# A change to a kernel

A Trainium2 kernel in raw Bass. Each change is traced through the code before it is run; then its result is given, and at the end why.

## The inputs

From the reference program:

~~~python
D_MODEL = 1024
BATCH = 1
SEQ = 512
DEPTH = 2
HEAD_DIM = 64
NSA_HEADS = 8
NSA_KV_HEADS = 2
NSA_GROUP = NSA_HEADS // NSA_KV_HEADS
SB_HEADS = 8
CMP_BLOCK = 32
CMP_STRIDE = 16
SLC_BLOCK = 64
SLC_TOPK = 16
WINDOW = 512
WIN_QBLOCK = 128
SLC_QCHUNK = 64
SB_QBLOCK = 128
D_FF = 2816
CONV_WIDTH = 3
ROPE_THETA = 10000.0
RMS_EPS = 1e-6
NEG_INF = -1e30
FORCE_BONUS = 1e4
NSA_WIDTH = NSA_HEADS * HEAD_DIM
KV_WIDTH = NSA_KV_HEADS * HEAD_DIM
SB_WIDTH = SB_HEADS * HEAD_DIM
IN_SPLITS = (NSA_WIDTH, 6 * KV_WIDTH, 3 * NSA_HEADS, 3 * SB_WIDTH, 2 * D_MODEL)
IN_WIDTH = sum(IN_SPLITS)
DEPTH_2 = 1
NA_HEADS = 8
NA_WIDTH = NA_HEADS * HEAD_DIM
NA_ROWS = 8
NA_COLS = 16
GRID_W = 64
DIL_PAIRS = ((128, 1), (512, 4), (2048, 16))
NB_GROUPS = len(DIL_PAIRS)
NB_HEADS_PER_GROUP = 4
NB_HEADS = NB_GROUPS * NB_HEADS_PER_GROUP
NB_WIDTH = NB_HEADS * HEAD_DIM
ALIBI_MAX_EXP = 8.0
LOCAL_QBLOCK = 64
N_IN = 3 * NA_WIDTH + 3 * NB_WIDTH + 2 * D_MODEL
NORM_EPS = 1e-6
def setup_inputs(seed=0):
    out = dict(first_inputs(seed))
    for name, value in second_inputs(seed + 1).items():
        if name != "x":
            out[name + "_2"] = value
    return out
def setup_inputs(seed=0):
    import zlib
    import numpy as np
    out = dict(_drawn_inputs(seed))
    spreads = {}
    factors = {'ck_pe': 28.492,
     'ck_b1': 48.519,
     'cv_pe': 4.859,
     'cv_b1': 7.888,
     'conv_b': 4.051,
     'g_post_ffn': 3.237,
     'ffn1_pre_g_2': 3.345,
     'ffn1_post_g_2': 4.931,
     'na_rpb_2': 2.773,
     'mix_post_g_2': 2.782,
     'ffn2_pre_g_2': 3.945,
     'ffn2_post_g_2': 5.8}
    for name, (base, spread) in spreads.items():
        noise = np.random.default_rng([zlib.crc32(name.encode()), seed]).standard_normal(out[name].shape)
        drawn = base * np.exp(spread * noise) if base else spread * noise
        out[name] = jnp.asarray(drawn.astype(out[name].dtype))
    for name, factor in factors.items():
        out[name] = (out[name] * factor).astype(out[name].dtype)
    return out
~~~

## The kernel

This version passes the check below. Parts that the changes do not touch are left out, as marked.

~~~python
import concourse.bass as bass
from concourse import mybir
from contextlib import ExitStack
import numpy as np
P = 128
T = 512
D = 1024
KT = D // P
TT = T // P
HD = 64
FF = 2816
FT = FF // P
# ... lines 13 to 29 left out
def _columns(parts):
    cols, at = {}, 0
# ... lines 32 to 42 left out
WIN = 2 * P
NA_KIND, NA_COL, NA_V = (0, 1, 1, 2), (0, 8, 24, 32), ((0, 1), (4, 5), (5, 6), (2, 3))
V_COL = (0, 16, 32, 48, 8, 24, 40)
BAND_KEY, BAND_V = (0, 64, 192, 256), ((0, 1), (4, 5), (5, 6), (2, 3))
# ... lines 47 to 61 left out
def shape_constants():
    c, c2 = np.zeros((P, CONST_N), np.float32), np.zeros((P, CONST2_N), np.float32)
    def put(name, a):
        to, (at, n) = (c, CONST_COLS[name]) if name in CONST_COLS else (c2, CONST2_COLS[name])
        to[:a.shape[0], at:at + n] = a
    r = np.arange(P)
    put("ident", np.eye(P))
    put("negtri", np.where(r[:, None] >= r[None, :], -1.0, 0.0))
# ... lines 70 to 94 left out
def build(nc, A, consts, consts2, toep, out):
# ... lines 96 to 99 left out
    ctx = ExitStack()
    with ctx:
        def sem(name):
            return ctx.enter_context(nc.semaphore(name))
# ... lines 104 to 110 stand in the diff
        strict_bf = keep("strict_bf", [P, P], bf16)
        zeros_bf = keep("zeros_bf", [P, P], bf16)
        sums = keep("sums", [P, CH, TT])
        halfsum = keep("halfsum", [P, TT])
        root1 = keep("root1", [P, TT])
        root2 = keep("root2", [P, TT])
        eps = keep("eps", [P, 1])
        warm = keep("warm", [P, 4])
        keep("gap_small", [P, 16])
        x = keep("x", [P, TT, D])
        raw = keep("raw", [P, 2, 2048])
        whi = keep("whi", [P, 2, 2048], f32r)
        with ExitStack() as same:
            wlo_sum = same.enter_context(nc.sbuf_tensor("wlo_sum", [P, 2, 2048], f32))
        wlo = keep("wlo", [P, 2, 2048], f32r)
        sq = keep("sq", [P, 2, T])
        acc = keep("acc", [P, T])
        tmp = keep("tmp", [P, 2, T])
        rs, tg, tu = sq, sq, tmp
        sE = (sq, tmp)
        def C(name):
# ... lines 132 to 137 stand in the diff
                self.stack.__enter__()
                return self
            def get(self, name, shape, dt=f32):
                return self.stack.enter_context(nc.sbuf_tensor(name, shape, dt))
            def __exit__(self, *a):
                self.stack.__exit__(*a)
        hh = keep("hh", [P, KT, T], f32r)
        with Region() as r:
            gp_d = r.get("gp_d", [P, D])
        hl = keep("hl", [P, KT, T], f32r)
        with Region() as r:
# ... lines 149 to 171 left out
            with Region() as q:
                onhi = q.get("onhi", [P, 4, T], f32r)
                onlo = q.get("onlo", [P, 4, T], f32r)
                with Region() as n:
                    nqT = n.get("nqT", [P, 4, T])
                    kT = n.get("kT", [P, 4, T])
                    nv = n.get("nv", [P, TT, 4 * HD])
                    cs = n.get("cs", [P, 32, NCMP])
                    kcT = n.get("kcT", [P, 2, NCMP])
                    vc = n.get("vc", [NCMP, 2, HD])
# ... lines 182 to 185 left out
                    with Region() as m:
                        kvA = m.get("kvA", [P, 2, T])
                        kvB = m.get("kvB", [P, 2, T])
                        w1 = m.get("w1", [P, 2, CMPL, HD])
                        w2 = m.get("w2", [P, HD])
                        hid = m.get("hid", [P, 2 * NCMP])
                    with Region() as m:
                        nP = m.get("nP", [P, 3, 2, T])
                        nPT = m.get("nPT", [P, 2, 2, T])
                        sv = m.get("sv", [P, TT, 8 * HD])
                        skT = m.get("skT", [P, 4, T])
                        sqT = m.get("sqT", [P, 4, T])
# ... lines 198 to 207 stand in the diff
                    ylo = n.get("ylo", [P, KT, T], f32r)
                    ga = n.get("ga", [P, T])
                    gb = n.get("gb", [P, T])
# ... lines 211 to 213 left out
        with Region() as r:
# ... lines 215 to 217 left out
            with Region() as q:
# ... lines 219 to 225 left out
                wsum = [[q.get(f"wsum_{name}{j}", [P, 3, 512], f32r) for name in ("hi", "lo")] for j in range(2)]
# ... lines 227 to 236 left out
            with Region() as q:
                cst2 = q.get("cst2", [P, CONST2_N])
                tab = q.get("tab", [P, 8, 8, BAND])
                with Region() as n:
                    bqT = n.get("bqT", [P, 3, 2, T])
                    bkT = n.get("bkT", [P, 3, 2, T])
                    with Region() as m:
                        bv0 = m.get("bv0", [P, 7, 4 * HD])
                        bv = m.get("bv", [P, 2, TT, 4 * HD])
# ... lines 246 to 256 left out
                with Region() as n:
                    av = n.get("av", [P, 7, 8 * HD])
# ... lines 259 to 282 left out
        def C2(name):
            at, n = CONST2_COLS[name]
            return cst2[:, at:at + n]
        pair = [ctx.enter_context(nc.psum_tensor(f"pair{i}", [P, 2, 512], f32)) for i in range(4)]
        bank = [pair[i // 2][:, i % 2, :] for i in range(8)]
# ... lines 288 to 294 left out
        SEMS = {}
        for name in """const_in const_rest const2_in table_in pos_in gp_in gp1_in gq_in zeros_set toep_zero toep_filled
            tables_t tables_copied ang_ready sin_done tables_ready negones_set
            tok_done sq0_done sq1_done half_set root1_done root2_done x_ready xg_ready turned hh_ready h_ready
# ... lines 299 to 305 stand in the diff
            bqk_act bqk_dve dtab_set dil_scores dil_biased dil_exp dil_scaled dil_transposed dil_copied dil_pv ob_copied ln_done lse_ready lseT_done lseT_ready mx_ready aexp_done
            hs_copied hs_set hs_hi hs_ready ws_set ws_hi raw_lo prod_done s1_done s2_done c22_done c_done silu_done mul_done a2_hi
            alpha_ready alpha_b alpha_used ob_hi ob_ready out_st""".split():
            SEMS[name] = sem(name)
        S = type("Named", (), SEMS)
        NSA = [step for t in range(4) for step in [(t, None, None)] + [(t, b, i) for b in range(2) for i in range(TT)]]
        NSA_SCORES = [k for k, step in enumerate(NSA) if step[1] is not None]
        NSA_AT = {k: a for a, k in enumerate(NSA_SCORES)}
        NK, NA_ = len(NSA), len(NSA_SCORES)
        SBN = 4 * TT
# ... lines 316 to 321 stand in the diff
        DIL_UNITS = [(DEPTH * VL + u // 2, u % 2) for u in range(34, 43)]
        NA_UNITS = [(DEPTH * VL + u // 2, u % 2) for u in range(43, 49)]
        def held(s0, i):
            return (2 * s0 + i) % 4
        def at_unit(v, s0, j):
            return v + (s0 + j) // 2, (s0 + j) % 2
        def spare(hi, lo):
            return [t.rearrange("p k c -> p (k c)") for t in (hi, lo)]
# ... lines 330 to 337 left out
        def quarters(u0, q):
            return (pair[u0 % 2], pair[1 - u0 % 2]) if q == 0 else (pair[2], pair[3])
# ... lines 340 to 351 left out
        def _(sp):
# ... lines 353 to 404 left out
            for l in range(DEPTH):
                for kv, name in enumerate(("ck", "cv")):
                    for d in range(2):
                        sp.dma_start(perows[:, 2 * l + kv, d * HD:(d + 1) * HD], A[name + "_pe"][l]).then_inc(S.table_in, 16)
                    sp.dma_start(cb1[kv * HD:(kv + 1) * HD, l:l + 1], A[name + "_b1"][l].rearrange("(p o) -> p o", o=1)).then_inc(S.table_in, 16)
# ... lines 410 to 414 left out
            for l in range(DEPTH):
# ... lines 416 to 425 left out
                for kv, name in enumerate(("ck", "cv")):
                    for d in range(2):
                        sp.dma_start(w1[d * HD:(d + 1) * HD, kv], A[name + "_w1"][l].rearrange("(p d) h -> d p h", d=HD)).then_inc(S.cmp_in, 16)
                    sp.dma_start(w2[kv * HD:(kv + 1) * HD, :], A[name + "_w2"][l]).then_inc(S.cmp_in, 16)
# ... lines 430 to 437 left out
                sp.wait_ge(S.so_lo, 4 * l + 4)
# ... lines 439 to 486 left out
        def _(pool):
            pool.memset(warm[:, 0:1], 0.0).then_inc(lo_ready, 2)
            def rest(v, s):
                pool.wait_ge(hi_ready, 2 * v + s + 1)
                pool.tensor_tensor(wlo[:, s, :], raw[:, s, :], whi[:, s, :].bitcast(f32), ALU.subtract).then_inc(lo_ready, 1)
# ... lines 492 to 497 left out
            def valued_rest(u):
                s = u % 2
                pool.wait_ge(hi_ready, u + 1)
                pool.tensor_tensor(wlo[:, s, 0:VN], raw[:, s, 0:VN], whi[:, s, 0:VN].bitcast(f32), ALU.subtract).then_inc(lo_ready, 1)
# ... lines 502 to 523 left out
            def sums_rest(u0, g):
                with pool.Fori(0, PAIRS) as i:
                    for q in range(2):
# ... lines 527 to 533 left out
                        pool.tensor_tensor(block_a(wlo, s, 1, 0), block_a(wlo_sum, s, 1, 0), block_a(whi, s, 1, 0).bitcast(f32),
                                           ALU.subtract).then_inc(lo_ready, 1)
            def spare_rest(u, to):
                hi, lo = to
                pool.wait_ge(hi_ready, u + 1)
                pool.tensor_tensor(lo, raw[:, u % 2, :], hi.bitcast(f32), ALU.subtract).then_inc(lo_ready, 1)
# ... lines 540 to 565 left out
        def _(act):
# ... lines 567 to 585 left out
            def post_root(v, s, b, i, s0):
# ... lines 587 to 594 left out
                act.activation(root1[:, i:i + 1], root1[:, i:i + 1], ACT.Exp, scale=-0.5).then_inc(S.root1_done, 1)
            def pre_root(m, i, first=False):
# ... lines 597 to 604 left out
                act.activation(root2[:, i:i + 1], root2[:, i:i + 1], ACT.Exp, scale=-0.5).then_inc(S.root2_done, 1)
# ... lines 606 to 693 left out
            with act.Fori(0, DEPTH) as l:
# ... lines 695 to 719 left out
                act.activation(nv[:, 0:2, :], pair[2][:, :, 0:2 * P], ACT.Copy).then_inc(S.v_ready, 1)
# ... lines 721 to 723 left out
                act.activation(gate[:, 2:4, :], pair[3][:, :, 2 * P:VG], ACT.Sigmoid).then_inc(S.gate_ready, 1)
# ... lines 725 to 729 left out
                def sb_qk(c, s):
                    tile(v0 + 3 + c, s, 0)
                    act.activation((sqT, skT)[c][:, 2 * s], bank[2 * s][:, :], ACT.Copy, scale=QSCALE if c == 0 else 1.0).then_inc(S.sqk_act, 1)
# ... lines 733 to 741 left out
                for g in range(2):
                    act.activation(kcT[(1 - g) * HD:(2 - g) * HD, 1], bank[4][g * HD:(g + 1) * HD, 0:NCMP], ACT.Copy)
# ... lines 744 to 746 left out
                act.activation(cs[:, :, :], cs[:, :, :], ACT.Exp).then_inc(S.cs_exp, 1)
                sb_qk(1, 1)
                def sb_v(s):
                    tile(v0 + 5, s, 0)
                    act.activation(sv[:, 0:2, s * 256:(s + 1) * 256], bank[7][:, :].rearrange("p (i c) -> p i c", i=2), ACT.Copy).then_inc(S.sqk_act, 1)
                def nsa_exp(a):
# ... lines 753 to 755 left out
                    for hf in range(2):
                        o = act.activation(nP[:, a % 3, hf, 0:w], nP[:, a % 3, hf, 0:w], ACT.Exp, scale=-1.0,
                                           bias=nstat[:, 0, 2 * a + hf:2 * a + hf + 1], accum_out=nstat[:, 1, 2 * a + hf:2 * a + hf + 1])
                    o.then_inc(S.nsa_exp, 1)
                def nsa_copy(k):
# ... lines 761 to 764 left out
                    act.activation(nPT[:, k % 2, :, 0:w], pair[2][:, :, 0:w], ACT.Copy).then_inc(S.nsa_copied, 1)
# ... lines 766 to 780 left out
                nsa_upper(3)
                act.preload_act_table_set("natural_log_exp_and_others")
                def sb_softplus(n):
                    w = sb_step(n)[2]
# ... lines 785 to 791 stand in the diff
                    act.drain()
                    act.activation(e, e, ACT.Ln, bias=1.0).then_inc(S.l_done, 1)
                sb_softplus(0)
                for n in range(SBN):
                    if n + 1 < SBN:
                        sb_softplus(n + 1)
                    if n == 7:
# ... lines 799 to 807 stand in the diff
                act.activation(ga[:, :], ga0[:, :], ACT.Sigmoid).then_inc(S.gates_set, 1)
                act.wait_ge(S.y_set, 8 * l + 1)
                tile(v0 + 6, 1, 0)
# ... lines 811 to 817 left out
                with act.Fori(0, FH) as i:
                    for s in range(2):
                        v = v0 + 16 + i
                        f = 2 * i + s
                        for mt, dst in ((0, tg), (1, tu)):
# ... lines 823 to 826 left out
                            at = 176 * l + f + FT * mt
                            act.activation(dst[:, 0], bank[2 * s + mt][:, :], ACT.Identity,
                                           bias=convc[:, bass.ds(at + 132, 1)], scale=convc[:, bass.ds(at + 88, 1)]).then_inc(S.aff_done, 1)
# ... lines 830 to 950 left out
            for u in range(9):
# ... lines 952 to 975 left out
                if u == 4:
                    act.wait_ge(S.bqk_dve, 3)
                    act.activation(bv0[0:HD, 4:7], bv0[HD:P, 0:3], ACT.Copy).then_inc(S.bqk_act, 1)
# ... lines 979 to 1009 left out
            for u, (v, s) in enumerate(NA_UNITS):
# ... lines 1011 to 1035 left out
                if u == 1:
                    act.wait_ge(S.mx_ready, 1)
                    act.activation(alp[:, :, :], alp[:, :, :], ACT.Exp).then_inc(S.aexp_done, 1)
# ... lines 1039 to 1064 left out
        def _(dve):
# ... lines 1066 to 1068 left out
            def lower(m, tiles, s0):
                for h, i in tiles:
                    dve.wait_ge(S.hh_ready, 8 * m + 2 * i + h + 1)
                    dve.tensor_tensor(hl[:, 4 * h:4 * h + 4, i * P:(i + 1) * P], bank[4 * h + held(s0, i)][:, :].rearrange("p (k c) -> p k c", k=4),
                                      hh[:, 4 * h:4 * h + 4, i * P:(i + 1) * P].bitcast(f32), ALU.subtract).then_inc(S.h_ready, 1)
            def by_tokens(s0, n, b, gp, scale=1.0, xg=None, gq=None, gp1=None, gp1_n=0):
# ... lines 1075 to 1091 left out
                dve.tensor_scalar(halfsum[:, :], sums[:, 0], 1.0 / D, EPS, ALU.mult, ALU.add).then_inc(S.half_set, 1)
# ... lines 1093 to 1123 left out
            def merged(v, s, yn, hi, lo, gab, first=None):
                for b, (vv, ss) in enumerate(((v, s), (v + s, 1 - s))):
                    tile(vv, ss, 1)
                    dve.wait_ge(S.gates_set, 2 * yn + b + 1)
                    at = first if first is not None and b == 0 else 2 * ss + 1
                    dve.tensor_tensor(tmp[:, b], bank[at][:, :], gab[b][:, :], ALU.mult).then_inc(dve_read, 1)
                dve.drain()
                dve.tensor_tensor(YSUM[:, :], tmp[:, 0], tmp[:, 1], ALU.add).then_inc(S.y_set, 1)
                dve.wait_ge(S.y2_hi, yn + 1)
                dve.tensor_tensor(lo, YSUM[:, :], hi.bitcast(f32), ALU.subtract).then_inc(S.y_ready, 1)
# ... lines 1134 to 1139 left out
            dve.memset(negones[:, :], -1.0).then_inc(S.negones_set, 1)
# ... lines 1141 to 1145 left out
            dve.tensor_scalar(ang[:, :], trr[:, :], C("invfreq"), None, ALU.mult)
            dve.drain()
            def rounded(turn):
                dve.tensor_scalar(trn[:, :], ang[:, :], 1.0 / TWO_PI, turn, ALU.mult, ALU.add)
                dve.drain()
                dve.tensor_scalar(trn[:, :], trn[:, :], ROUND, None, ALU.add)
                dve.drain()
                dve.tensor_scalar(trn[:, :], trn[:, :], ROUND, None, ALU.subtract)
            def reduced(dst, add):
                src = ang
                for part in TURN_PARTS:
                    dve.drain()
                    dve.scalar_tensor_tensor(dst[:, :], trn[:, :], -part, src[:, :], ALU.mult, ALU.add)
                    src = dst
                dve.drain()
                if add:
                    dve.tensor_scalar(dst[:, :], dst[:, :], add, None, ALU.add)
# ... lines 1163 to 1179 left out
                lower(0, ((0, i), (1, i)), 0)
            reduced(trr, 0.0)
            rounded(0.25)
            reduced(ang, TWO_PI / 4)
# ... lines 1184 to 1189 stand in the diff
            dve.drain().then_inc(S.tables_ready, 1)
            with dve.Fori(0, DEPTH) as l:
                v0 = l * VL
                base = lambda c, l=l: l * c
                rope = []
                def roped(v, s, mt, scale, out, last_read):
# ... lines 1196 to 1203 left out
                    dve.tensor_tensor(out, tmp[:, 0], tmp[:, 1], ALU.add).then_inc(S.rope_done, 1)
# ... lines 1205 to 1211 left out
                def with_pe(dst, src, kv, first):
                    pe_row = peT[:, bass.ds(2 * l + kv, 1), first:first + 16].broadcast_to([P, CMPL, 16])
                    return dve.tensor_tensor(dst.rearrange("p (n c) -> p n c", c=16), src.rearrange("p (n c) -> p n c", c=16), pe_row, ALU.add)
# ... lines 1215 to 1224 left out
                dve.tensor_copy(nv[:, 2:4, :], pair[3][:, :, 0:2 * P]).then_inc(S.v_ready_dve, 1)
                def sb_qk(c, s):
                    tile(v0 + 3 + c, s, 1)
                    dve.tensor_scalar((sqT, skT)[c][:, 2 * s + 1], bank[2 * s + 1][:, :], QSCALE if c == 0 else 1.0, None, ALU.mult).then_inc(S.sqk_dve, 1)
                    dve.drain().then_inc(dve_read, 1)
                def sb_v(s):
                    tile(v0 + 5, s, 1)
                    dve.tensor_copy(sv[:, 2:4, s * 256:(s + 1) * 256], bank[7][:, :].rearrange("p (i c) -> p i c", i=2)).then_inc(S.sqk_dve, 1)
# ... lines 1233 to 1237 left out
                madd = C("cmpadd").rearrange("p (o i c) -> p o i c", o=1, i=TT).broadcast_to([P, 4, TT, NCMP])
                mmul = C("cmpmul").rearrange("p (o i c) -> p o i c", o=1, i=TT).broadcast_to([P, 8, TT, NCMP])
                for b in range(2):
                    dve.tensor_tensor(cs[:, :].rearrange("p (t g i) c -> p g t i c", g=2, i=TT)[:, b],
                                      bank[4 + b][:, :].rearrange("p (h i c) -> p h i c", h=4, i=TT)[:, :, :, 0:NCMP], madd, ALU.add)
# ... lines 1243 to 1262 left out
                def nsa_max(a):
# ... lines 1264 to 1268 left out
                    for hf in range(2):
                        o = dve.tensor_tensor_reduce(nP[:, a % 3, hf, 0:w], pair[a % 2][:, hf, 0:w], acc[:, T - w:T],
                                                     -1.0, 3e38, ALU.add, ALU.min, nstat[:, 0, 2 * a + hf:2 * a + hf + 1])
# ... lines 1272 to 1283 left out
                def cmp_copy(k):
# ... lines 1285 to 1287 left out
                    dve.tensor_copy(nPT[0:NCMP, k % 2, :, :], pair[2][0:NCMP, :, :]).then_inc(S.nsa_copied, 1)
                def nsa_lower(t):
                    dve.wait_ge(S.nsa_ohi, 4 * l + t + 1)
                    dve.tensor_tensor(onlo[:, t], bank[6][:, :], onhi[:, t].bitcast(f32), ALU.subtract).then_inc(S.nsa_ofree, 1)
# ... lines 1292 to 1303 left out
                    if k % 18 == 17:
                        sb_v(k // 18)
                nsa_lower(3)
                def sb_sums(n):
# ... lines 1308 to 1323 stand in the diff
                    dve.drain()
                    dve.tensor_tensor(oslo[:, t], bank[6][:, :], oshi[:, t].bitcast(f32), ALU.subtract).then_inc(S.so_lo, 1)
                for n in range(SBN):
                    sb_sums(n)
                    if n % TT == 1 and n > TT:
                        sb_outputs(n // TT - 1)
                    if n == 9:
                        tile(v0 + 6, 0, 0)
                        dve.tensor_copy(ga0[:, :], bank[7][:, :]).then_inc(S.gate0_copied, 1)
# ... lines 1333 to 1338 left out
                with dve.Fori(0, FH) as i:
                    for s in range(2):
                        v = v0 + 16 + i
                        f = 2 * i + s
                        for mt, dst in ((0, tg), (1, tu)):
                            tile(v, s, mt)
                            at = 176 * l + f + FT * mt
                            dve.wait_ge(S.aff_done, 2 * FT * l + 2 * f + mt + 1)
                            ps = bank[2 * s + mt]
                            dve.scalar_tensor_tensor(dst[:, 0, 1:T], ps[:, 0:T - 1], convc[:, bass.ds(at + 44, 1)], dst[:, 0, 1:T], ALU.mult, ALU.add)
                            dve.drain()
                            o = dve.scalar_tensor_tensor(dst[:, 0, 2:T], ps[:, 0:T - 2], convc[:, bass.ds(at, 1)], dst[:, 0, 2:T], ALU.mult, ALU.add)
# ... lines 1351 to 1355 left out
                        dve.tensor_tensor(a1lo[:, bass.ds(f, 1)].rearrange("p o t -> p (o t)"), tu[:, 1],
                                          a1hi[:, bass.ds(f, 1)].rearrange("p o t -> p (o t)").bitcast(f32), ALU.subtract).then_inc(S.act_ready, 1)
# ... lines 1358 to 1360 left out
            def paired(u0, g):
# ... lines 1362 to 1369 left out
                def sums(i, q, first=False):
# ... lines 1371 to 1380 left out
                    dve.tensor_tensor(to(2), to(1), block_a(raw, s, 0, 0), ALU.add).then_inc(S.ws_set, 1)
                def last_sum(i, q):
                    s = (u0 + q) % 2
                    dve.drain()
                    dve.tensor_tensor(block_a(wlo_sum, s, 1, 0), block_a(raw, s, 0, 1),
                                      wsum_f[q][:, 2].rearrange("p (k c) -> p k c", k=4), ALU.subtract).then_inc(S.ws_set, 1)
                def raw_lower(i, q):
# ... lines 1388 to 1390 left out
                    dve.tensor_tensor(block_a(wlo, s, 1, 1), block_a(raw, s, 1, 1), block_a(whi, s, 1, 1).bitcast(f32), ALU.subtract).then_inc(S.raw_lo, 1)
# ... lines 1392 to 1405 left out
                def second_sum(i, q):
# ... lines 1407 to 1411 left out
                    dve.tensor_tensor(s2, ab[:, 1, 0:256], s1, ALU.add).then_inc(S.s2_done, 1)
                def last_quarter(i, q):
                    n = N0 + 2 * i + q
                    cd = quarters(u0, q)[1]
                    dve.drain()
                    dve.wait_ge(S.prod_done, 6 * n + 4)
                    dve.tensor_tensor(s4, cd[:, 1, 0:256], s2, ALU.add)
                    dve.drain()
                    dve.tensor_tensor(cd[:, 1, 0:256], cd[:, 0, 0:256], s4, ALU.add).then_inc(S.c22_done, 1)
                def late(i, q, h):
                    n = N0 + 2 * i + q
                    part = quarters(u0, q)[h][:, 1 - h, 0:256]
# ... lines 1424 to 1428 left out
                    dve.tensor_tensor(part, part, s2 if h else s4, ALU.add).then_inc(S.c_done, 1)
                    if h == 1 and q == 0:
                        dve.drain().then_inc(dve_read, 1)
                def product_lower(k):
                    dve.wait_ge(S.a2_hi, FT * g + k + 1)
                    dve.tensor_tensor(a2lo[:, k], a2[:, k], a2hi[:, k].bitcast(f32), ALU.subtract).then_inc(S.act_ready, 1)
                dve.drain()
                dve.tensor_tensor(first_block, hh[:, 0:4, 0:256].bitcast(f32), hl[:, 0:4, 0:256].bitcast(f32), ALU.add)
                dve.wait_ge(S.hs_copied, g + 1)
                for i in range(2):
                    o = dve.scalar_tensor_tensor(tokens(hsum_f[:, 1, 2], i), turned(0, i + 2), -1.0, tokens(hsum_f[:, 1, 1], i),
                                                 ALU.mult, ALU.subtract)
                o.then_inc(S.hs_set, 1)
                dve.drain()
                for i in range(2):
                    o = dve.tensor_tensor(turned(0, i + 2), tokens(first_block, i), turned(0, i + 2), ALU.subtract)
                o.then_inc(S.hs_set, 1)
                dve.drain()
                for i in range(2):
                    second = tokens(hsum_f[:, 1, 1], i)
                    o = dve.tensor_tensor(second, second, turned(0, i + 2), ALU.subtract)
                o.then_inc(S.hs_set, 1)
                dve.wait_ge(S.hs_hi, 4 * g + 1)
                dve.tensor_tensor(hsum[:, 1, 2], hsum_f[:, 1, 2], hsum[:, 0, 2].bitcast(f32), ALU.subtract).then_inc(S.hs_ready, 1)
                dve.wait_ge(S.hs_hi, 4 * g + 2)
                for i in range(2):
                    o = dve.tensor_tensor(tokens(hsum[:, 1, 0], i), turned(0, i + 2), tokens(hsum[:, 0, 0], i).bitcast(f32), ALU.subtract)
                o.then_inc(S.hs_ready, 1)
                whole_product(0)
                for i in range(2):
                    o = dve.tensor_tensor(turned(1, i), turned(1, i), tokens(hsum_f[:, 1, 1], i), ALU.subtract)
# ... lines 1460 to 1462 left out
                dve.tensor_tensor(hsum[:, 1, 1], hsum_f[:, 1, 1], hsum[:, 0, 1].bitcast(f32), ALU.subtract).then_inc(S.hs_ready, 1)
                whole_product(1)
                sums(0, 0, True)
                whole_product(2)
                last_sum(0, 0)
# ... lines 1468 to 1481 stand in the diff
                late(0, 0, 1)
                def up_period(i):
                    raw_lower(i + 1, 0)
                    second_sum(i, 1)
                    last_quarter(i, 1)
                    sums(i + 1, 1)
                    late(i, 1, 0)
                    last_sum(i + 1, 1)
# ... lines 1490 to 1492 left out
                with dve.Fori(0, PAIRS - 2) as i:
# ... lines 1494 to 1496 left out
                    last_quarter(i + 1, 0)
                    sums(i + 2, 0)
                    late(i + 1, 0, 0)
                    last_sum(i + 2, 0)
# ... lines 1501 to 1503 left out
                for q in range(2):
                    second_sum(PAIRS - 1, q)
                    last_quarter(PAIRS - 1, q)
# ... lines 1507 to 1519 left out
            def dil_bias(a):
# ... lines 1521 to 1525 left out
                for hf in range(2):
                    for m, i in enumerate(tiles):
                        h = 2 * t + hf
                        col = 16 * g + 4 * h + i
                        at = BAND_KEY[i] - P * i + P
                        far = dtab0[:, h, at:at + WIN] if g == 0 else dtab[:, 4 * (g - 1) + h]
                        o = dve.tensor_tensor_reduce(bP[:, a % 3, hf, m * P:m * P + n], pair[(a + 1) % 2][:, hf, m * P:m * P + n], far,
                                                     -1.0, 3e38, ALU.add, ALU.min, bstat[:, 0, col:col + 1])
                o.then_inc(S.dil_biased, 1)
            for u in range(9):
# ... lines 1536 to 1553 left out
                if u == 4:
                    dve.wait_ge(S.bqk_act, 3)
                    dve.tensor_copy(bv0[HD:P, 4:7], bv0[0:HD, 1:4]).then_inc(S.bqk_dve, 1)
# ... lines 1557 to 1570 left out
            dve.tensor_tensor(lse[:, :], lse[:, :], bstat[:, 0, :], ALU.subtract).then_inc(S.lse_ready, 1)
            def alpha_lower(t):
# ... lines 1573 to 1575 left out
                dve.tensor_tensor(oblo[:, t], bank[4 + t % 2][:, :], obhi[:, t].bitcast(f32), ALU.subtract).then_inc(S.ob_ready, 1)
# ... lines 1577 to 1644 left out
            def na_lower(t):
                dve.wait_ge(S.na_ohi, t + 1)
                dve.tensor_tensor(oalo[:, t], bank[6 + t % 2][:, :], oahi[:, t].bitcast(f32), ALU.subtract).then_inc(S.na_ofree, 1)
# ... lines 1648 to 1662 left out
        def _(pe):
# ... lines 1664 to 1704 left out
            def tokens_major(v, s, n, c0, outs):
                for i in range(TT):
                    b, at = outs(i)
# ... lines 1708 to 1717 left out
            def h_tiles(m):
                def ready(k):
# ... lines 1720 to 1758 left out
            def turn(m, xg, s0, i):
                for h in range(CH):
                    pe.wait_ge(S.xg_ready, 8 * m + 2 * i + h + 1)
                    for k in range(4):
                        at = h * 512 + k * P
                        o = pe.transpose(bank[4 * h + held(s0, i)][:, k * P:(k + 1) * P], xg[:, i % XH, at:at + P], ident)
                    o.then_inc(S.turned, 1)
            def first_in_halves(v, s, m, xg):
                opened(v, s)
                for q in range(2):
                    at = slice(256 * q, 256 * q + 256)
# ... lines 1770 to 1798 left out
            for i in range(TT):
                for h in range(CH):
                    pe.wait_ge(S.xg_ready, 2 * i + h + 1)
                    for k in range(4):
                        at = h * 512 + k * P
# ... lines 1804 to 1813 left out
            for l in range(DEPTH):
# ... lines 1815 to 1860 left out
                for h in range(8):
                    rows = slice((h % 2) * HD, (h % 2 + 1) * HD)
                    for i in range(TT):
                        at = ((h // 2) * TT + i) * 32
# ... lines 1865 to 1867 left out
                def sb_v(t, j):
# ... lines 1869 to 1871 left out
                    if j == 0 and t > 0:
                        pe.wait_ge((S.sqk_dve, S.sqk_act)[t % 2], 6 * l + 5 + (t - 1) // 2)
# ... lines 1874 to 1888 left out
                def nsa_transpose(k):
# ... lines 1890 to 1897 left out
                    else:
                        a = NSA_AT[k]
                        pe.wait_ge(S.nsa_scaled, NA_ * l + a + 1)
                        for hf in range(2):
                            for j in range(i + 1):
                                o = pe.transpose(pair[2][:, hf, j * P:(j + 1) * P], nP[:, a % 3, hf, j * P:(j + 1) * P], ident)
                    o.then_inc(S.nsa_transposed, 1)
                def nsa_values(k):
                    t, b, i = NSA[k]
                    pe.wait_ge(S.nsa_copied, NK * l + k + 1)
                    ob_ = bank[6]
                    if b is None:
                        if t >= 1:
                            pe.wait_ge(S.nsa_ofree, 4 * l + t)
                        for hf in range(2):
                            o = pe.matmul(ob_[hf * HD:(hf + 1) * HD, :], vc[:, t // 2, :], nPT[0:NCMP, k % 2, hf, :], start=True, stop=False)
                    else:
                        at = b * 2 * HD + (t // 2) * HD
                        for j in range(i + 1):
                            for hf in range(2):
                                o = pe.matmul(ob_[hf * HD:(hf + 1) * HD, i * P:(i + 1) * P], nv[:, j, at:at + HD],
                                              nPT[:, k % 2, hf, j * P:(j + 1) * P], start=False, stop=b == 1 and i == TT - 1 and j == i)
                    o.then_inc(S.nsa_pv, 1)
                pe.wait_ge(S.sqk_act, 6 * l + 3)
                pe.wait_ge(S.sqk_dve, 6 * l + 3)
                nsa_score(0)
                pe.wait_ge(S.sqk_act, 6 * l + 4)
                pe.wait_ge(S.sqk_dve, 6 * l + 4)
# ... lines 1926 to 1939 left out
                def z_scores(n):
                    t, j, w = sb_step(n)
                    if n >= 3:
                        pe.wait_ge(S.w_ready, SBN * l + n - 2)
                    for hf in range(2):
                        rows = slice(hf * HD, (hf + 1) * HD)
                        pe.matmul(pair[n % 3][:, hf, 0:w], skT[rows, t, j * P:(j + 1) * P], sqT[rows, t, j * P:T], start=True, stop=False)
                    for hf in range(2):
                        o = pe.matmul(pair[n % 3][:, hf, 0:P], ident_bf[:, :], strict_bf[:, :], start=False, stop=True)
                    o.then_inc(S.z_done, 1)
# ... lines 1950 to 1961 stand in the diff
                    ob_ = bank[6]
                    if j == TT - 1:
                        if t >= 1:
                            pe.wait_ge(S.so_lo, 4 * l + t)
                        else:
                            pe.wait_ge(S.nsa_ofree, 4 * l + 4)
                        add_zeros(6, True)
# ... lines 1969 to 1977 stand in the diff
                z_scores(2)
                def first_gated(c):
                    if c == 0:
                        opened(v0 + 6, 0)
                        pe.wait_ge(S.sqk_act, 6 * l + 6)
                        pe.wait_ge(S.sqk_dve, 6 * l + 6)
                    if c == KT:
                        pe.wait_ge(S.gate0_copied, l + 1)
# ... lines 1986 to 1990 left out
                for n in range(SBN):
                    if n < KT:
                        first_gated(n)
                    elif n >= SBN - 4:
                        first_gated(n - 4)
                    z_minus_sums(n)
                    if n >= 1:
                        sb_values(n - 1)
                        if n + 2 < SBN:
                            z_scores(n + 2)
                sb_values(SBN - 1)
                pe.wait_ge(S.w_ready, SBN * (l + 1))
                gated(v0 + 6, 1, (oshi, oslo), 4, lambda: pe.wait_ge(S.so_lo, 4 * l + 4))
# ... lines 2004 to 2015 left out
            def paired(u0, m, g, xg):
                N0 = PU * g
                def product(out, wt, inp, first=True):
                    for k in range(4):
                        for a, b in ((0, 0), (0, 1), (1, 0)):
                            o = pe.matmul(out, wt[a](k), inp[b](k), start=first and k == 0 and a + b == 0, stop=k == 3 and a == 1, skip_group_check=True)
# ... lines 2022 to 2083 left out
            def turned_band(g):
# ... lines 2085 to 2089 left out
                for i in range(TT):
                    for f in range(2):
                        at = (i % 2) * 256 + f * P
# ... lines 2093 to 2107 left out
            def dil_transpose(a):
# ... lines 2109 to 2111 left out
                for hf in range(2):
                    for b in range(2):
                        at = hf * WIN + b * P
# ... lines 2115 to 2211 left out
            def na_transpose(a):
# ... lines 2213 to 2217 left out
                for hf in range(2):
                    for b in range(2):
                        at = hf * WIN + b * P
# ... lines 2221 to 2270 left out
~~~

## The check

Each version is built for the chip and then run in the instruction-level simulator with its race detector on. The run must end, and the outputs must be finite and agree with the reference within bounds. A version can fail by a data race, a semaphore race, a deadlock, NaN or inf, wrong values, a read of memory that it has not written, or a refusal by the build. The simulator fills memory that was never written with NaN and refuses most reads of bytes that still belong to an earlier tile.

## Change 1, to the kernel above

~~~diff
--- before.py
+++ after.py
@@ -104,7 +104,7 @@
         def keep(name, shape, dt=f32):
             return ctx.enter_context(nc.sbuf_tensor(name, shape, dt))
         cst = keep("cst", [P, CONST_N])
-        keep("gap_diag", [P, 2, P])
+        neg_r = keep("neg_r", [P, 2, P], f32r)
         negones = keep("negones", [P, P])
         ident_bf = keep("ident_bf", [P, P], bf16)
         keep("gap_causal", [P, P], bf16)
@@ -132,6 +132,7 @@
             at, n = CONST_COLS[name]
             return cst[:, at:at + n]
         ident = C("ident")
+        SBW = 2 * P * sum(range(1, TT + 1))
         class Region:
             def __enter__(self):
                 self.stack = ExitStack()
@@ -198,10 +199,9 @@
                 oshi = q.get("oshi", [P, 4, T], f32r)
                 oslo = q.get("oslo", [P, 4, T], f32r)
                 with Region() as n:
-                    sL = n.get("sL", [P, 2, 2, T])
-                    sLs = n.get("sLs", [P, 3, 2, 3 * P])
-                    n.get("gap_sb", [P, 256])
-                    sW = n.get("sW", [P, 3, 2, T])
+                    sLhi = n.get("sLhi", [P, SBW], f32r)
+                    sLlo = n.get("sLlo", [P, SBW], f32r)
+                    sW = n.get("sW", [P, SBW])
                     ga0 = n.get("ga0", [P, T])
                 with Region() as n:
                     yhi = n.get("yhi", [P, KT, T], f32r)
@@ -299,7 +299,7 @@
             rs_ready rope_done k_exchanged cmp_in kvAB_ready v_ready v_ready_dve gate_ready
             cmp_hid cmp_act cmp_out cmp_ready cs_done cs_masked cs_exp cs_probs
             nsa_scores nsa_max nsa_exp nsa_scaled nsa_transposed nsa_copied nsa_pv nsa_ohi nsa_ofree
-            sqk_act sqk_dve z_done l_done L_ready Ls_ready arg_done w_ready spv_done so_lo gate0_copied
+            sqk_act sqk_dve z_done l_done L_ready L_hi L_lo neg_set arg_done w_ready spv_done so_lo gate0_copied
             gates_set y_set y2_hi y_ready
             aff_done conv_done gelu_done act_mul act_hi_done act_ready
             bv_turned bv_act bv_dve aqk_act aqk_dve av_turned av_act av_dve tab_in namask_set na_scores na_biased na_exp na_scaled na_transposed na_copied na_pv na_ohi na_ofree
@@ -316,6 +316,10 @@
         def sb_step(n):
             j = TT - 1 - n % TT
             return n // TT, j, T - j * P
+        def sb_part(tensor, n):
+            j, w = sb_step(n)[1:]
+            at = P * (TT - 1 - j) * (TT - j)
+            return tensor[:, at:at + 2 * w].rearrange("p (h c) -> p h c", h=2)
         DIL = [(0, t, i, (i,)) for t in range(2) for i in range(TT)] + [(g, t, 2 * u, (2 * u, 2 * u + 1)) for g in (1, 2) for t in range(2) for u in range(2)]
         ND, DIL_END = len(DIL), (4, 8, 10, 12, 14, 16)
         DIL_KIND = [(0, 0), (0, 1), (0, 2), (1, 0), (1, 1), (1, 2), (2, 2), (2, 0), (2, 1)]
@@ -785,7 +789,7 @@
                     e = sE[n % 2][:, :, 0:w]
                     act.wait_ge(S.z_done, SBN * l + n + 1)
                     if n >= 2:
-                        act.wait_ge(S.L_ready, SBN * l + n - 1)
+                        act.wait_ge(S.L_lo, SBN * l + n - 1)
                     act.activation(e, pair[n % 3][:, :, 0:w], ACT.Abs)
                     act.drain()
                     act.activation(e, e, ACT.Exp, scale=-1.0)
@@ -799,9 +803,9 @@
                         upper(v0 + 6, 1)
                     w = sb_step(n)[2]
                     act.wait_ge(S.arg_done, SBN * l + n + 1)
-                    if n >= 3:
-                        act.wait_ge(S.spv_done, SBN * l + n - 2)
-                    act.activation(sW[:, n % 3, :, 0:w], pair[n % 3][:, :, 0:w], ACT.Exp).then_inc(S.w_ready, 1)
+                    if n >= TT:
+                        act.wait_ge(S.spv_done, SBN * l + n - TT + 1)
+                    act.activation(sb_part(sW, n), pair[n % 3][:, :, 0:w], ACT.Exp).then_inc(S.w_ready, 1)
                 upper(v0 + 7, 0)
                 act.wait_ge(S.spv_done, SBN * (l + 1))
                 act.wait_ge(S.gate0_copied, l + 1)
@@ -1184,6 +1188,8 @@
             dve.wait_ge(S.const_rest, 16)
             dve.tensor_copy(strict_bf[:, :], C("strictneg"))
             dve.tensor_copy(acc[:, 3 * P:T], C("causal"))
+            dve.tensor_copy(neg_r[:, 0], negones[:, :])
+            dve.tensor_copy(neg_r[:, 1], C("negtri")).then_inc(S.neg_set, 1)
             dve.wait_ge(S.sin_done, 2)
             dve.tensor_scalar(sinT[:, :], sinT[:, :], C("sinsign"), None, ALU.mult)
             dve.wait_ge(S.tables_copied, 1)
@@ -1308,16 +1314,15 @@
                     t, j, w = sb_step(n)
                     dve.drain()
                     dve.wait_ge(S.l_done, SBN * l + n + 1)
-                    if n >= 2:
-                        dve.wait_ge(S.arg_done, SBN * l + n - 1)
-                    L, Ls = sL[:, n % 2], sLs[:, n % 3]
-                    dve.scalar_tensor_tensor(L[:, :, 0:w], pair[n % 3][:, :, 0:w], 0.0, sE[n % 2][:, :, 0:w], ALU.max, ALU.add).then_inc(S.L_ready, 1)
-                    if j > 0:
-                        dve.drain()
-                        o = dve.tensor_copy(Ls[:, :, 0:P], L[:, :, 0:P])
-                        if j < TT - 1:
-                            o = dve.tensor_tensor(Ls[:, :, P:w], L[:, :, P:w], sLs[:, (n - 1) % 3, :, 0:w - P], ALU.add)
-                        o.then_inc(S.Ls_ready, 1)
+                    L = sE[n % 2][:, :, 0:w]
+                    hi, lo = sb_part(sLhi, n), sb_part(sLlo, n)
+                    dve.scalar_tensor_tensor(L, pair[n % 3][:, :, 0:w], 0.0, L, ALU.max, ALU.add).then_inc(S.L_ready, 1)
+                    dve.drain()
+                    if t >= 1:
+                        dve.wait_ge(S.arg_done, SBN * l + TT * t)
+                    dve.tensor_copy(hi, L).then_inc(S.L_hi, 1)
+                    dve.drain()
+                    dve.tensor_tensor(lo, L, hi.bitcast(f32), ALU.subtract).then_inc(S.L_lo, 1)
                 def sb_outputs(t):
                     dve.wait_ge(S.spv_done, SBN * l + TT * t + TT)
                     dve.tensor_copy(oshi[:, t], bank[6][:, :])
@@ -1468,14 +1473,14 @@
                 raw_lower(0, 0)
                 sums(0, 1, True)
                 whole_product(3)
-                last_sum(0, 1)
                 second_sum(0, 0)
                 dve.wait_ge(S.hs_hi, 4 * g + 4)
                 for i in range(2):
                     o = dve.tensor_tensor(hl[:, 0:4, (i + 2) * P:(i + 3) * P], turned(1, i), hh[:, 0:4, (i + 2) * P:(i + 3) * P].bitcast(f32), ALU.subtract)
                 o.then_inc(S.hs_ready, 1)
+                last_quarter(0, 0)
+                last_sum(0, 1)
                 raw_lower(0, 1)
-                last_quarter(0, 0)
                 late(0, 0, 0)
                 sums(1, 0)
                 last_sum(1, 0)
@@ -1950,12 +1955,14 @@
                 def z_minus_sums(n):
                     t, j, w = sb_step(n)
                     pe.wait_ge(S.L_ready, SBN * l + n + 1)
-                    if j < TT - 1:
-                        pe.wait_ge(S.Ls_ready, (TT - 1) * 4 * l + (TT - 1) * t + TT - 1 - j)
+                    for m in range(1, TT - j):
+                        for tensor in (sLhi, sLlo):
+                            for hf in range(2):
+                                pe.matmul(pair[n % 3][:, hf, m * P:w], neg_r[:, 0], sb_part(tensor, n - m)[:, hf], start=False, stop=True, skip_group_check=True)
+                    for ready, tensor in ((S.L_hi, sLhi), (S.L_lo, sLlo)):
+                        pe.wait_ge(ready, SBN * l + n + 1)
                         for hf in range(2):
-                            pe.matmul(pair[n % 3][:, hf, P:w], negones[:, :], sLs[:, (n - 1) % 3, hf, 0:w - P], start=False, stop=True, skip_group_check=True)
-                    for hf in range(2):
-                        o = pe.matmul(pair[n % 3][:, hf, 0:w], C("negtri"), sL[:, n % 2, hf, 0:w], start=False, stop=True, skip_group_check=True)
+                            o = pe.matmul(pair[n % 3][:, hf, 0:w], neg_r[:, 1], sb_part(tensor, n)[:, hf], start=False, stop=True, skip_group_check=True)
                     o.then_inc(S.arg_done, 1)
                 def sb_values(n):
                     t, j, w = sb_step(n)
@@ -1969,9 +1976,10 @@
                     pe.wait_ge(S.w_ready, SBN * l + n + 1)
                     for hf in range(2):
                         h = 2 * t + hf
-                        o = pe.matmul(ob_[hf * HD:(hf + 1) * HD, j * P:T], sv[:, j, h * HD:(h + 1) * HD], sW[:, n % 3, hf, 0:w], start=False, stop=j == 0)
+                        o = pe.matmul(ob_[hf * HD:(hf + 1) * HD, j * P:T], sv[:, j, h * HD:(h + 1) * HD], sb_part(sW, n)[:, hf], start=False, stop=j == 0)
                     o.then_inc(S.spv_done, 1)
                 pe.wait_ge(S.nsa_max, NA_ * (l + 1))
+                pe.wait_ge(S.neg_set, 1)
                 z_scores(0)
                 z_scores(1)
                 pe.wait_ge(S.nsa_copied, NK * (l + 1))
~~~

### Trace

1. The diff, in order.
   - `gap_diag` becomes `neg_r` [P,2,P] f32r, the same bytes. `SBW` is new.
   - `sL`, `sLs`, `gap_sb` and `sW` become `sLhi`, `sLlo` and `sW`, each [P,SBW].
   - Semaphore `Ls_ready` goes; `L_hi`, `L_lo` and `neg_set` come.
   - `sb_part` is new.
   - Act: softplus waits on `L_lo`; the `sW` write uses a new slot and a new `spv_done` count.
   - DVE setup: two copies into `neg_r`.
   - DVE `sb_sums`: L is formed in place in `sE`, then split into hi and lo.
   - DVE `paired`: `last_sum(0, 1)` and `last_quarter(0, 0)` move.
   - PE: `z_minus_sums` and `sb_values` use the new operands; one wait on `neg_set`.

2. Slots. `SBW` = 256*(1+2+3+4) = 2560. In `sb_part`, j=3 gives at=0, length 256. j=2 gives 256, length 512. j=1 gives 768, length 768. j=0 gives 1536, length 1024, ending at 2560. The slots are disjoint and exactly fill the tile.

3. Space. The old columns are 2048 + 2304 + 256 + 3072 = 7680; the new are 3*2560 = 7680. `ga0` keeps its address and the total is unchanged.

4. Does the new layout clobber a live NSA tile? The region follows `oshi` and `oslo`, so it lies over `nv`, `cs`, `kcT`, `vc`, the tiles of the omitted lines, `nP` and `nPT`. The first DVE write comes after `nsa_lower(3)`, which waits on `S.nsa_ohi` for t=3. That value is made from bank 6, whose accumulation ends with the last `nsa_values`, so PE reads of `nv`, `vc` and `nPT` are over. Act writes `sW` only after `arg_done`, which needs PE after `L_ready`, hence the same point. `sv` is live, but the old `ga0` already ended at this address, so no live tile is newly covered.

5. `neg_r`. `negones` is set by DVE long before, with several `dve.drain()` between. `C("negtri")` is copied after `dve.wait_ge(S.const_rest, 16)`. The increment sits on the second copy, and DVE is strict FIFO, so both have landed when it fires. PE waits `neg_set` >= 1 before `z_scores(0)`. The values -1 and 0 are exact when rounded to f32r.

6. DVE at n=0: `L = sE[0][:, :, 0:128]` is written by act, ending with `l_done` = 1. The in-place `scalar_tensor_tensor` has identical input and output addresses and reads `pair[0]`; `L_ready` becomes 1. A drain follows, then the copy into hi (`L_hi`), a drain, then lo (`L_lo`). Each same-engine read after write has a drain, which matters since the Trainium skill's VectorE page says back-to-back operations do not by themselves make such a read safe.

7. Is `sE` overwritten too early? Softplus(2) writes `sE[0]` after `L_lo` >= 16l+1, the lo subtraction of step 0, which is the last reader. PE no longer reads L. At n=15 the wait is 16l+14, step 13's lo. This closes.

8. Are hi and lo overwritten while PE reads them? At n=4 (t=1) DVE waits `arg_done` >= 16l+4. That is step 3's final matmul, and steps 0 to 3 are the only readers of t=0's slots, since m stops at TT-1-j. At n=12 the wait is 12. For t=0 in layer 1, the `z_done` behind `l_done` comes from a PE matmul after all of layer 0's; the skill's TensorE page states that matmuls complete in program order.

9. PE reads. At n=3 (j=0, w=512): m=1 reads step 2 (width 384) into columns 128:512; m=2 reads step 1 (256) into 256:512; m=3 reads step 0 (128) into 384:512. Every shape matches, and column m*P of the output is query block j+m, as is column 0 of step n-m's tile. PE waited on both `L_hi` and `L_lo` for those steps in its own earlier `z_minus_sums`. The own block waits for hi, then lo. hi plus lo times -1 replaces the running sum, and adding lo recovers what hi's rounding loses.

10. PSUM. `L_ready` follows the DVE read of `pair[n % 3]`, and `l_done` follows act's Abs read, so PE writes only afterwards. `start=True` in `z_scores` covers 0:w of each bank; every later matmul accumulates inside it. Both operands are f32r, a moving width is at most 512, and the output is fp32.

11. `sW`. Act at n=4 waits `spv_done` >= 1, which is step 0, the previous user of the j=3 slot; at n=15 it waits 12, step 11. `sb_values(n)` reads the same `sb_part` after `w_ready` n+1. `yhi` and `ylo` later cover these tiles, but act waits `spv_done` 16(l+1) first, and every hi/lo matmul precedes that on PE.

12. Deadlock in the loop? `sb_outputs(0)` at n=5 waits `spv_done` 4. PE issues `sb_values(3)` after `z_minus_sums(4)`, whose L values DVE made at n=4; exp of step 3 sits behind softplus(4), needing `L_lo` 3. DVE at n=4 needs `arg_done` 4, which needs only step 3's values. No cycle.

13. The `paired` prologue. Now `second_sum(0, 0)`, the `hs_hi` 4g+4 wait and `last_quarter(0, 0)` precede `last_sum(0, 1)`. Could act or PE need unit 1's `ws_set` before giving `hs_hi` 4 or product 4 of unit 0? `last_quarter` waits `prod_done` 6n+4, a count inside unit 0. The act and PE lines for this prologue are left out, so the order is not closed by print.

14. Data in that move. `last_quarter` opens with a drain, so `s2` is complete; it drains after `s4`, which `late(0, 0, 0)` reads. `last_sum` has its own drain after `sums(0, 1, True)`, and its operands `raw`, `wsum_f[1]` and `wlo_sum` are not named in the steps it moved past. `raw_lower(0, 1)` still precedes `late`.

15. Weighing: the stick-breaking rewrite closes at each count, and no printed line fails. The riskiest new access is the overwrite of `sLhi` at t>=1, closed by `dve.wait_ge(S.arg_done, SBN * l + TT * t)`. The remaining doubt is a possible hang from the reordered prologue, which depends on lines left out. The forecast is a pass.

Verdict before the run: it passes the check (chance of passing: 79 in 100).

### Result

The version passed the check. It also gave the right result on a Trainium2 chip.

## Why change 1 passed

A near version read memory that it had not written, or went out of bounds:

~~~text
RuntimeError: Attempt to read data for sbuf tensor sv (id: 70) accessed memory that's potentially conflicting with
  - sW (line 142, 
~~~

From that version to this one (the hunks that bear on the fault; 3 others are left out):

~~~diff
--- before.py
+++ after.py
@@ -133,5 +133,5 @@
             return cst[:, at:at + n]
         ident = C("ident")
-        SLR = 2 * P * (2 + 2 + 3 + 4)
+        SBW = 2 * P * sum(range(1, TT + 1))
         class Region:
             def __enter__(self):
@@ -200,7 +200,7 @@
                 oslo = q.get("oslo", [P, 4, T], f32r)
                 with Region() as n:
-                    sL = n.get("sL", [P, 2, 2, T])
-                    sLr = n.get("sLr", [P, 2, SLR], f32r)
-                    sW = n.get("sW", [P, 3, 2, T])
+                    sLhi = n.get("sLhi", [P, SBW], f32r)
+                    sLlo = n.get("sLlo", [P, SBW], f32r)
+                    sW = n.get("sW", [P, SBW])
                     ga0 = n.get("ga0", [P, T])
                 with Region() as n:
@@ -314,11 +314,11 @@
         NK, NA_ = len(NSA), len(NSA_SCORES)
         SBN = 4 * TT
-        def sb_split(n):
-            t, j, w = sb_step(n)
-            at = (256 * (t % 2), 512, 1024, 1792)[TT - 1 - j]
-            return [sLr[:, x, at:at + 2 * w].rearrange("p (h c) -> p h c", h=2) for x in range(2)]
         def sb_step(n):
             j = TT - 1 - n % TT
             return n // TT, j, T - j * P
+        def sb_part(tensor, n):
+            j, w = sb_step(n)[1:]
+            at = P * (TT - 1 - j) * (TT - j)
+            return tensor[:, at:at + 2 * w].rearrange("p (h c) -> p h c", h=2)
         DIL = [(0, t, i, (i,)) for t in range(2) for i in range(TT)] + [(g, t, 2 * u, (2 * u, 2 * u + 1)) for g in (1, 2) for t in range(2) for u in range(2)]
         ND, DIL_END = len(DIL), (4, 8, 10, 12, 14, 16)
@@ -790,5 +790,5 @@
                     act.wait_ge(S.z_done, SBN * l + n + 1)
                     if n >= 2:
-                        act.wait_ge(S.L_ready, SBN * l + n - 1)
+                        act.wait_ge(S.L_lo, SBN * l + n - 1)
                     act.activation(e, pair[n % 3][:, :, 0:w], ACT.Abs)
                     act.drain()
@@ -1315,10 +1315,10 @@
                     dve.drain()
                     dve.wait_ge(S.l_done, SBN * l + n + 1)
-                    if n >= 2:
-                        dve.wait_ge(S.arg_done, SBN * l + n - 1)
-                    L = sL[:, n % 2, :, 0:w]
-                    hi, lo = sb_split(n)
-                    dve.scalar_tensor_tensor(L, pair[n % 3][:, :, 0:w], 0.0, sE[n % 2][:, :, 0:w], ALU.max, ALU.add).then_inc(S.L_ready, 1)
+                    L = sE[n % 2][:, :, 0:w]
+                    hi, lo = sb_part(sLhi, n), sb_part(sLlo, n)
+                    dve.scalar_tensor_tensor(L, pair[n % 3][:, :, 0:w], 0.0, L, ALU.max, ALU.add).then_inc(S.L_ready, 1)
                     dve.drain()
+                    if t >= 1:
+                        dve.wait_ge(S.arg_done, SBN * l + TT * t)
                     dve.tensor_copy(hi, L).then_inc(S.L_hi, 1)
                     dve.drain()
~~~

The easiest place to break is the footprint of the new tiles. They are laid over the finished NSA tiles, while `sv`, which lies above `nP` and `nPT`, is still read by `sb_values`.

In columns per partition, the old kernel used 2048 + 2304 + 256 + 3072 = 7680 before `ga0`. The line `SBW = 2 * P * sum(range(1, TT + 1))` gives 2560, and three tiles of that size make 7680 again. So `ga0` still spans 7680 to 8192, and the region ends where it did.

The near version kept `sL` (2048), added `sLr` (2 × 2816 = 5632) and kept `sW` (3072). Its `sW` therefore spanned 7680 to 10752, which is 3072 columns further. The message names exactly that pair: a read of `sv` met `sW`. The exact start of `sv` depends on lines left out.

The saved space is paid for by forming L inside `sE` and giving each step width one slot. `act.wait_ge(S.L_lo, SBN * l + n - 1)` protects the reused `sE`, and `dve.wait_ge(S.arg_done, SBN * l + TT * t)` protects the reused hi and lo slots.

The rule, that bytes of a tile still in use may not be taken, comes from the check's statement and the message.

The trace in hindsight. The forecast was right. Steps 3 and 4 decided it: 7680 columns before and after, and `ga0` ending at its old address below the live `sv`. Step 15 ranked the `sLhi` overwrite as riskiest, but the near run broke on the footprint.

Step 12 is false where it says `arg_done` 4 "needs only step 3's values". The matmuls of step 3 also read the hi and lo parts of steps 0, 1 and 2, and PE first passes `sb_values(1)` and `z_scores(4)`, both needing `w_ready` at 16l+2. Those are earlier steps, so no cycle follows.

Step 13 left the `paired` prologue open because of left-out lines; the pass settles that it does not hang. Step 4 also leans on left-out `nsa_ohi` lines.

To carry over. When new tiles are laid over a region whose neighbours are still live, add up the columns before and after, and check that the region's end has not moved into a tile that is still read.
